# A change to a kernel

A Trainium2 kernel in Tile. Each change is traced through the code before it is run; then its result is given, and at the end why.

## The inputs

From the reference program:

~~~python
D_MODEL = 1024
BATCH = 1
SEQ = 1024
DEPTH = 2
CONV_WIDTH_MIX = D_MODEL // 2
CONV_GROUPS = 8
CONV_K = 3
DIFF_HEADS = 4
DIFF_HEAD_DIM = 64
DIFF_WIDTH = DIFF_HEADS * 2 * DIFF_HEAD_DIM
IN_WIDTH = 3 * CONV_WIDTH_MIX + 3 * DIFF_WIDTH
SPLITS = [CONV_WIDTH_MIX, 2 * CONV_WIDTH_MIX, 3 * CONV_WIDTH_MIX,
          3 * CONV_WIDTH_MIX + DIFF_WIDTH, 3 * CONV_WIDTH_MIX + 2 * DIFF_WIDTH]
Q_BLOCK = 128
ROPE_THETA = 10000.0
SUBLN_EPS = 1e-5
RWKV_HEAD = 64
RWKV_HEADS = D_MODEL // RWKV_HEAD
LORA_DECAY = 64
LORA_AAA = 64
LORA_MV = 32
LORA_GATE = 160
GN_EPS = 64e-5
D_FF = 2816
FFN_CONV_K = 3
DN_ALPHA = (2 * DEPTH) ** 0.25
DN_BETA = (8 * DEPTH) ** -0.25
LN_EPS = 1e-5
N_EVEN = (DEPTH + 1) // 2
N_ODD = DEPTH // 2
kernel_name = 'hybrid_shortconv_diffattn_rwkv7_deepnorm'
~~~

The reference program's inputs, by name, type and shape:

~~~text
x: float32 [1, 1024, 1024]
ev_w_in: float32 [1, 1024, 3072]
ev_conv_w: float32 [1, 3, 512]
ev_lam_q1: float32 [1, 64]
ev_lam_k1: float32 [1, 64]
ev_lam_q2: float32 [1, 64]
ev_lam_k2: float32 [1, 64]
ev_subln_g: float32 [1, 128]
ev_w_out: float32 [1, 1024, 1024]
rw_mix: float32 [1, 6, 1024]
rw_w_r: float32 [1, 1024, 1024]
rw_w_k: float32 [1, 1024, 1024]
rw_w_v: float32 [1, 1024, 1024]
rw_w_o: float32 [1, 1024, 1024]
rw_w0: float32 [1, 1024]
rw_w1: float32 [1, 1024, 64]
rw_w2: float32 [1, 64, 1024]
rw_a0: float32 [1, 1024]
rw_a1: float32 [1, 1024, 64]
rw_a2: float32 [1, 64, 1024]
rw_g1: float32 [1, 1024, 160]
rw_g2: float32 [1, 160, 1024]
rw_k_k: float32 [1, 1024]
rw_k_a: float32 [1, 1024]
rw_r_k: float32 [1, 16, 64]
rw_gn_g: float32 [1, 1024]
rw_gn_b: float32 [1, 1024]
rw_v0: float32 [0, 1024]
rw_v1: float32 [0, 1024, 32]
rw_v2: float32 [0, 32, 1024]
ffn_w_up: float32 [2, 1024, 5632]
ffn_conv_w: float32 [2, 3, 5632]
ffn_conv_b: float32 [2, 5632]
ffn_w_down: float32 [2, 2816, 1024]
ln1_g: float32 [2, 1024]
ln1_b: float32 [2, 1024]
ln2_g: float32 [2, 1024]
ln2_b: float32 [2, 1024]
~~~

## The kernel

This version passes the check below. Parts that the changes do not touch are left out, as marked.

~~~python
import math
from contextlib import ExitStack
import numpy as np
import concourse.bass as bass
import concourse.tile as tile
from concourse import mybir
from concourse._compat import with_exitstack
F32 = mybir.dt.float32
F32R = mybir.dt.float32r
AF = mybir.ActivationFunctionType
ALU = mybir.AluOpType
AX = mybir.AxisListType
P = 128
T = 1024
D = 1024
KT = D // P
FF = 2816
NC = FF // P
ALPHA = 4.0 ** 0.25
LN_EPS = 1e-5
GN_EPS = 64e-5
SUB_EPS = 1e-5
LAM_INIT = 0.8 - 0.6 * math.exp(-0.0)
DECAY_C = math.exp(-0.5)
NEG = -1.0e30
SOLVE_AHEAD = 300
# ... lines 27 to 36 left out
NPAR = _n
class Kern:
    def __init__(self, ctx, tc, ins, out):
# ... lines 40 to 43 left out
        self.pu = ctx.enter_context(tc.tile_pool(name="pu", bufs=40))
        self.pw = ctx.enter_context(tc.tile_pool(name="pw", bufs=6))
        self.pr = ctx.enter_context(tc.tile_pool(name="pr", bufs=2))
        self.ph = ctx.enter_context(tc.tile_pool(name="ph", bufs=2))
        self.ps = ctx.enter_context(tc.tile_pool(name="ps", bufs=4))
        self.pc = ctx.enter_context(tc.tile_pool(name="pc", bufs=1))
        self.pA = ctx.enter_context(tc.tile_pool(name="pA", bufs=2, space=bass.MemoryType.PSUM))
        self.pB = ctx.enter_context(tc.tile_pool(name="pB", bufs=4, space=bass.MemoryType.PSUM))
        self.pd = ctx.enter_context(tc.tile_pool(name="pd", bufs=1, space=bass.MemoryType.DRAM))
        self.par = self.pc.tile([P, NPAR], F32, name="par")
        nc.sync.dma_start(self.par, ins["par"])
        self.ident = self.pc.tile([P, P], F32, name="ident")
        nc.sync.dma_start(self.ident, ins["ident"])
        self.mhalf = self.pc.tile([P, 16], F32, name="mhalf")
        nc.vector.memset(self.mhalf, -0.5)
    def nm(self, s):
        self.uid += 1
        return f"{s}_{self.uid}"
    def U(self, s="u", dt=F32, shape=(P, 1024)):
        return self.pu.tile(list(shape), dt, tag="u", name=self.nm(s))
    def W(self, s="w", dt=F32R):
        return self.pw.tile([P, 1024], dt, tag="w", name=self.nm(s))
    def RAW(self, s="raw"):
        return self.pr.tile([P, 1024], F32, tag="raw", name=self.nm(s))
    def H(self, s="h"):
        return self.ph.tile([P, 512], F32, tag="h", name=self.nm(s))
    def S(self, w, s="s", tag=None, bufs=None):
        kw = {"bufs": bufs} if bufs else {}
        return self.ps.tile([P, w], F32, tag=tag or f"s{w}", name=self.nm(s), **kw)
    def A(self, s="psA"):
        return self.pA.tile([P, 1024], F32, tag="A", name=self.nm(s))
    def B(self, s="psB"):
        return self.pB.tile([P, 512], F32, tag="B", name=self.nm(s))
    def pc_(self, name, i=0):
        o, w = _cols[name]
        return self.par[:, o + i:o + i + 1]
    def split(self, raw, hi, lo):
        self.nc.scalar.copy(hi, raw)
        self.nc.vector.tensor_sub(lo, raw, hi.bitcast(F32))
    def load_split(self, src, alloc, s="w"):
        raw = self.RAW()
        self.nc.sync.dma_start(raw, src)
        hi, lo = alloc(s + "h", F32R), alloc(s + "l", F32R)
        self.split(raw, hi, lo)
        return hi, lo
    def mm3(self, ps, ah, al, bh, bl, first, last):
        nc = self.nc
        nc.tensor.matmul(ps, ah, bh, start=first, stop=False)
        nc.tensor.matmul(ps, ah, bl, start=False, stop=False)
        nc.tensor.matmul(ps, al, bh, start=False, stop=last)
    def split_half(self, src, s="x"):
        t = self.U(s, F32R)
        self.nc.scalar.copy(t[:, :512], src)
        self.nc.vector.tensor_sub(t[:, 512:], src, t[:, :512].bitcast(F32))
        return t
    def col_tile(self, ps, wh, wl, xs, h):
        for kt in range(KT):
            ks = slice(kt * P, kt * P + P)
            x = xs[h][kt]
            self.mm3(ps, wh[:, ks], wl[:, ks], x[:, :512], x[:, 512:], kt == 0, kt == KT - 1)
    def ln_stats(self, r):
        nc = self.nc
        st = self.S(12, "bst")
        for j in range(2):
            nc.vector.bn_stats(st[:, j * 6:j * 6 + 6], r[:, j * 512:j * 512 + 512])
        mv = self.S(2, "mv")
        nc.vector.bn_aggr(mv, st)
        rs = self.S(1, "rstd")
        nc.gpsimd.tensor_scalar(rs, mv[:, 1:2], 1.0, LN_EPS, ALU.mult, ALU.add)
        nc.gpsimd.tensor_tensor(rs, rs, self.mhalf[:, 0:1], op=ALU.pow)
        return mv, rs
    def ln_norm(self, r):
        mv, rs = self.ln_stats(r)
        self.nc.vector.tensor_scalar(r, r, mv[:, 0:1], rs, ALU.subtract, ALU.mult)
        return r
    def bc_row(self, src_row, scale=None):
        t = self.U("bc")
        self.nc.sync.dma_start(t, src_row.broadcast_to([P, D]))
        if scale is not None:
            self.nc.gpsimd.tensor_scalar(t, t, scale, 0.0, ALU.mult, ALU.add)
        return t
    def ln_affine(self, dst, z, gbc, bbc, eng):
        eng.tensor_tensor(dst, z, gbc, op=ALU.mult)
        eng.tensor_tensor(dst, dst, bbc, op=ALU.add)
    def to_channels(self, zs, half, gname, bname, xs=None, xf=None):
        nc = self.nc
        hs = slice(half * 512, half * 512 + 512)
        for kt in range(KT):
# ... lines 132 to 136 left out
            if xs is not None:
# ... lines 138 to 140 left out
                xs[half].append(x)
    def ffn(self, l, xs, acc, tail):
        nc = self.nc
        wup, wdn = self.ins["wup"], self.ins["wdn"]
# ... lines 145 to 223 left out
    def mixer0(self):
        nc, ins = self.nc, self.ins
        xs = [[], []]
        for kt in range(KT):
# ... lines 228 to 233 left out
        mneg = self.pc.tile([P, P], F32, tag="sq", name="mneg")
        ones = self.pc.tile([P, 1], F32, name="ones")
# ... lines 236 to 239 left out
        subg = self.pc.tile([P, 1], F32, name="subg")
# ... lines 241 to 244 left out
        lam = self.pc.tile([P, 4], F32, name="lam")
# ... lines 246 to 256 left out
        def proj_half(w, h):
            ps = self.B("pj")
            self.col_tile(ps, w[0], w[1], xs, h)
            return ps
# ... lines 261 to 319 left out
        def softmax_tile(hd, i, ats, sub):
            L = (i + 1) * P
# ... lines 322 to 386 left out
        def seq(*gens):
            for g in gens:
                yield from g
        def run_all(g):
            for _ in g:
                pass
        run_all(seq(qk_unit(0, 0), qk_unit(0, 1), v_unit(0)))
        for hd in range(4):
# ... lines 395 to 401 left out
    def token_operand(self, fs):
        ys = [[self.split_half(f[:, h * 512:h * 512 + 512], "y") for f in fs] for h in range(2)]
        def get(kt, t):
            y, o = ys[t // 4][kt], (t % 4) * P
            return y[:, o:o + P], y[:, 512 + o:512 + o + P]
        return get
    def rwkv(self, xf):
        nc, ins = self.nc, self.ins
        pc, pd = self.pc, self.pd
        par = self.par
        mixo = _cols["mix"][0]
        der = pc.tile([P, 80], F32, name="der")
# ... lines 414 to 420 left out
        ind = pc.tile([P, 2], F32, name="ind")
        nc.sync.dma_start(ind, ins["ind"])
        blk = pc.tile([P, P], F32, tag="sq", name="blk")
        nc.sync.dma_start(blk, ins["blk"])
        msk = pc.tile([P, P], F32, name="msk")
        nc.sync.dma_start(msk, ins["msk"])
        gc = pc.tile([64, 8, 2, 16], F32, name="gc")
        gateS = [pd.tile([4, P, T], F32, name=f"gateS{i}") for i in range(2)]
        vTS = [pd.tile([P, T], F32, name=f"vTS{i}") for i in range(8)]
        bvS = [pd.tile([4, P, T], F32, name=f"bvS{i}") for i in range(2)]
        vS = pd.tile([8, P, D], F32, name="vS")
        kS = [[pd.tile([4, P, 2, 512], F32, name=f"kS{q}_{i}") for i in range(2)] for q in range(4)]
        def variant(i, kt):
            xm = self.U("xm")
            nc.scalar.activation(xm, xf[kt], AF.Identity, scale=onem(i * 8 + kt))
            nc.vector.scalar_tensor_tensor(xm[:, 1:], xf[kt][:, :T - 1], self.pc_("mix", i * 8 + kt), xm[:, 1:], ALU.mult, ALU.add)
            return xm
# ... lines 438 to 454 left out
        nc.scalar.activation(gf, ga, AF.Tanh, scale=0.5)
# ... lines 456 to 459 left out
        nc.scalar.activation(gf2, gb, AF.Tanh, scale=0.5)
# ... lines 461 to 472 left out
        for ct in range(8):
# ... lines 474 to 495 left out
        def project(i, w, evac):
            xs = [[], []]
            for kt in range(KT):
                xm = variant(i, kt)
                for h in range(2):
                    xs[h].append(self.split_half(xm[:, h * 512:h * 512 + 512], "xv"))
            for ct in range(8):
                wh, wl = self.load_split(w[ct], self.W, "wp")
                ps = self.A("pr")
                for h in range(2):
                    self.col_tile(ps[:, h * 512:h * 512 + 512], wh, wl, xs, h)
                evac(ct, ps)
        def v_evac(ct, ps):
            f = self.U("vT")
            nc.scalar.copy(f, ps)
            nc.sync.dma_start(vTS[ct], f)
            o = self.U("vtok")
            for h in range(2):
                pt = self.B("vt")
                for j in range(4):
                    nc.tensor.transpose(pt[:, j * P:j * P + P], f[:, (h * 4 + j) * P:(h * 4 + j + 1) * P], self.ident)
                nc.scalar.copy(o[:, h * 512:h * 512 + 512], pt)
            nc.sync.dma_start(vS[:, :, ct * P:ct * P + P].rearrange("t p c -> p t c"), o.rearrange("p (t c) -> p t c", c=P))
        project(3, ins["wv"], v_evac)
        rT = []
        def r_evac(ct, ps):
            f = self.U("rT")
            nc.scalar.copy(f, ps)
            rT.append(f)
        project(0, ins["wr"], r_evac)
        def lora2_w(j, lo_first):
            raw = self.RAW()
            nc.sync.dma_start(raw, ins["lo2"][j])
            st, tmp = self.U("l2s", F32R), self.U("l2t", F32R)
            hi, lo = (slice(64, 128), slice(0, 64)) if lo_first else (slice(0, 64), slice(64, 128))
            nc.scalar.copy(tmp, raw)
            nc.scalar.copy(st[hi, :], raw[hi, :])
            nc.vector.tensor_sub(st[lo, :], raw[lo, :], tmp[lo, :].bitcast(F32))
            return st
# ... lines 535 to 537 left out
        nc.sync.dma_start(cmask, ins["cmask"].broadcast_to([P, T]))
        ch = lambda ap: ap.rearrange("p (c s) -> p c s", s=64)
        ch2 = lambda ap: ap.rearrange("p (c a s) -> p c a s", a=2, s=64)
        qac = lambda ap: ap.rearrange("p (q a c s) -> p q a c s", q=2, a=2, s=64)
        qc = lambda ap: ap.rearrange("p (q c s) -> p q c s", q=2, s=64)
        def lora2(st, rows, hi, cs):
            ps = self.A("l2")
            for h in range(2):
                hs = slice(h * 512, h * 512 + 512)
                nc.tensor.matmul(ps[:, hs], st[:, cs], hi[:, hs], start=True, stop=False)
                nc.tensor.matmul(ps[:, hs], st[rows, cs], hid[rows, hs], start=False, stop=True)
            return ps
        def k_evac(ct, psk):
# ... lines 551 to 563 left out
            nc.gpsimd.tensor_scalar(e1, e1, 0.5, 0.5, ALU.mult, ALU.add)
            nc.vector.tensor_tensor_scan(e2, cmask, e1, 0.0, ALU.mult, ALU.add)
            nc.scalar.activation(e1, e2, AF.Exp, scale=-DECAY_C)
            nc.scalar.activation(e2, e2, AF.Exp, scale=DECAY_C)
            for hd in range(2):
                nc.scalar.copy(gc[:, ct, hd, :], ch(e1)[hd * 64:hd * 64 + 64, :, 63])
            pss = self.B("ss")
            for t in range(8):
                nc.tensor.matmul(pss[:, 2 * t:2 * t + 2], sq[:, t * P:t * P + P], ind, start=True, stop=True)
            rs = self.S(16, "krs")
            nc.vector.tensor_scalar(rs, pss[:, :16], 1e-24, None, ALU.max)
# ... lines 575 to 594 left out
            for h in range(2):
                hs = slice(h * 512, h * 512 + 512)
                bv_ = ch2(bk[h])
                nc.vector.scalar_tensor_tensor(bv_[:, :, 0, :], ch(ta[:, hs]), 0.5, ch(e2[:, hs]), ALU.mult, ALU.mult)
                nc.vector.tensor_mul(bv_[:, :, 1, :], ch(kp[:, hs]), ch(e2[:, hs]))
            for h in range(2):
                for qq in range(2):
                    q = 2 * h + qq
                    for o, src in ((0, ar[h]), (1, bk[h])):
                        nc.sync.dma_start(kS[q][ct // 4][ct % 4, :, o], src[:, qq * 512:qq * 512 + 512])
            nc.vector.scalar_tensor_tensor(kp, kp, self.pc_("rk", ct), rT[ct], ALU.mult, ALU.mult)
# ... lines 606 to 614 left out
        ST = self.U("ST")
        nc.vector.memset(ST[0:64, :], 0.0)
        YS = [[pd.tile([P, 1024], F32, name=f"YS{q}_{i}") for i in range(2)] for q in range(4)]
        mbc = [msk[:, j * 64:j * 64 + 64].rearrange("p (o t) -> p o t", o=1).broadcast_to([P, 8, 64]) for j in range(2)]
        def load1(q, g):
            K4 = []
            for j in range(4):
                k4 = self.W("k4", F32)
                nc.sync.dma_start(k4, kS[q][g][j].rearrange("p k c -> p (k c)"))
                K4.append(k4)
            return K4
        def prepare1(q, g, u):
            K4, XS, AR = u["K4"], [], []
            tD = pd.tile([2, 32, 32, 32], F32, name=self.nm("tD"))
            for k in range(2):
                xs, ar = self.U("xs"), self.U("ar")
                for pi in range(2):
                    k4 = K4[2 * k + pi]
                    ps = self.A("am")
                    for hd in range(2):
                        rows = slice(hd * 64, hd * 64 + 64)
                        for c in range(4):
                            o = (hd * 4 + c) * P
                            nc.tensor.matmul(ps[:, o:o + P].rearrange("p (a t) -> p a t", a=2), k4[rows, 512 + c * P:640 + c * P], k4[rows, :512].rearrange("p (a c t) -> p a c t", a=2, t=64)[:, :, c, :], start=True, stop=True)
                    pv = ps.rearrange("p (h a t) -> p h a t", a=2, t=64)
                    for j, dst in ((0, xs), (1, ar)):
                        nc.vector.tensor_mul(dst[:, pi * 512:pi * 512 + 512].rearrange("p (h t) -> p h t", t=64), pv[:, :, j, :], mbc[j])
                    if pi == 0:
                        yield
                xv = xs.rearrange("p (h t) -> p h t", t=64)
                for b in range(2):
                    bs = slice(b * 32, b * 32 + 32)
                    nc.sync.dma_start(tD[b, k * 16:k * 16 + 16].rearrange("h s t -> s h t"), xv[bs, :, bs])
                XS.append(xs)
                AR.append(ar)
                yield
            u["XS"], u["AR"] = XS, AR
            BKT = []
            for k in range(2):
                bt = self.U("bkt")
                pt = self.A("bt")
                for pi in range(2):
                    for c in range(4):
                        o = pi * 512 + c * P
                        nc.tensor.transpose(pt[:, o:o + P], K4[2 * k + pi][:, 512 + c * P:640 + c * P], self.ident)
                nc.scalar.copy(bt, pt)
                BKT.append(bt)
                if k == 0:
                    G = self.U("G")
                    tDf = tD.rearrange("b h s t -> (b h) (s t)")
                    nc.sync.dma_start(G[0:64, :], tDf)
                    nc.sync.dma_start(G[64:128, :], tDf)
                    yield
            u["BKT"] = BKT
            R = self.U("R")
            Gv = G.rearrange("p (s t) -> p s t", t=32)
            Rv = R[:, :512].rearrange("p (j t) -> p j t", t=32)
            for pa in range(2):
                hp = slice(pa * 64, pa * 64 + 64)
                nc.vector.tensor_copy(Rv[hp], G[hp, :].rearrange("p (j a t) -> p j a t", a=2, t=32)[:, :, pa, :])
            for s in range(1, 31):
                nj, nt = (s + 1) // 2, 31 - s
                tv = R[:, 512:512 + nj * nt].rearrange("p (j t) -> p j t", t=nt)
                with self.tc.high_priority(SOLVE_AHEAD):
                    nc.vector.tensor_tensor(tv, Rv[:, :nj, s:s + 1].broadcast_to([P, nj, nt]),
                                            Gv[:, s:s + 1, s + 1:].broadcast_to([P, nj, nt]), op=ALU.mult)
                    nc.vector.tensor_add(Rv[:, :nj, s + 1:], Rv[:, :nj, s + 1:], tv)
                if s % 8 == 0:
                    yield
            for pa in range(2):
                nc.vector.memset(R[pa * 64:pa * 64 + 64, :512][:, pa::34], 1.0)
            nc.vector.tensor_copy(G[:, :512].rearrange("p (t j) -> p t j", j=16), Rv.rearrange("p j t -> p t j"))
            tT = pd.tile([2, 32, 16, 2, 32], F32, name=self.nm("tT"))
            tU = pd.tile([32, 32, 32], F32, name=self.nm("tU"))
            for pa in range(2):
                nc.sync.dma_start(tT[:, :, :, pa, :].rearrange("b h j t -> (b h) j t"), Rv[pa * 64:pa * 64 + 64])
                nc.sync.dma_start(tU[:, :, pa * 16:pa * 16 + 16], G[pa * 64:pa * 64 + 32, :512].rearrange("p (t j) -> p t j", j=16))
            u["tT"], u["tU"] = tT, tU
            yield
        def prepare2(q, g, u):
            XS, tT, tU = u["XS"], u["tT"], u["tU"]
            TT = self.U("TT")
            tv = TT.rearrange("p (h t) -> p h t", t=64)
            for k in range(2):
                nc.gpsimd.memset(tv[64 * k + 32:64 * k + 64, :, 0:32], 0.0)
                for b in range(2):
                    nc.sync.dma_start(tv[64 * k + 32 * b:64 * k + 32 * b + 32, :, b * 32:b * 32 + 32],
                                      tT[b, k * 16:k * 16 + 16].rearrange("h j a t -> (j a) h t"))
                nc.sync.dma_start(XS[k].rearrange("p (h t) -> p h t", t=64)[0:32, :, 0:32],
                                  tU[k * 16:k * 16 + 16].rearrange("h t j -> t h j"))
            u["TT"] = TT
            yield
            for k in range(2):
                pt = self.A("mg")
                r2 = slice(64 * k + 32, 64 * k + 64)
                for hh in range(16):
                    a = XS[k][:, hh * 64:hh * 64 + 64]
                    nc.tensor.matmul(pt[r2, hh * 32:hh * 32 + 32], a[0:32, 32:64], a[0:32, 0:32], start=True, stop=True)
                pm = self.H("pm")
                nc.vector.tensor_copy(pm[r2, :].rearrange("p (h j a) -> p h j a", a=2, j=16), pt[r2, :512].rearrange("p (h a j) -> p h j a", a=2, j=16))
                for hh in range(16):
                    nc.tensor.matmul(pt[0:32, 512 + hh * 32:544 + hh * 32], pm[r2, hh * 32:hh * 32 + 32], TT[r2, hh * 64 + 32:hh * 64 + 64], start=True, stop=True)
                nc.scalar.copy(tv[64 * k:64 * k + 32, :, 32:64], pt[0:32, 512:].rearrange("p (h t) -> p h t", t=32))
                yield
            for k in range(2):
                xv = XS[k].rearrange("p (i h t) -> p i h t", i=2, h=2)
                for hd in range(2):
                    nc.sync.dma_start(xv[0:64, :, hd], kS[q][g][2 * k:2 * k + 2, hd * 64:hd * 64 + 64, 0, 0:256].rearrange("i p t -> p i t"))
            SV, UV = [], []
            for k in range(2):
                sv, uv = self.U("sv"), self.U("uv")
                for t in (sv, uv):
                    nc.sync.dma_start(t[64:128, :].rearrange("p (a v) -> p a v", a=2),
                                      vS[2 * q + k, :, g * 512:g * 512 + 512].rearrange("(a s) v -> s a v", a=2))
                SV.append(sv)
                UV.append(uv)
            u["SV"], u["UV"] = SV, UV
            RB = []
            for hd in range(2):
                rb = self.U("rb")
                nc.sync.dma_start(rb[0:64, :].rearrange("p (i t) -> p i t", i=4),
                                  kS[q][g][:, hd * 64:hd * 64 + 64, 0, 256:512].rearrange("i p t -> p i t"))
                RB.append(rb)
            u["RB"] = RB
            yield
        def recur(q, g, u, pump, late):
            XS, AR, TT, BKT, RB, SV, UV = (u[n] for n in ("XS", "AR", "TT", "BKT", "RB", "SV", "UV"))
            O = self.U("O")
            nc.scalar.copy(SV[0][0:64, 0:512], ST[0:64, g * 512:g * 512 + 512])
            po = [None]
            def heads(sg, c):
                return [(i, hd, (i * 8 + hd * 4 + c) * 64, (c % 2) * 512 + sg * 256 + (i * 2 + hd) * 64) for i in range(2) for hd in range(2)]
            def output(c, sg):
                k, cc = c // 2, c % 2
                if cc == 0 and sg == 0:
                    po[0] = self.B("po")
                for n, (i, hd, o, vo) in enumerate(heads(sg, c)):
                    out = po[0][cc * 64:cc * 64 + 64, sg * 256 + n * 64:sg * 256 + n * 64 + 64]
                    ro = (2 * sg + i) * 256 + c * 64
                    nc.tensor.matmul(out, AR[sg][:, o:o + 64], UV[k][:, vo:vo + 64], start=True, stop=False)
                    nc.tensor.matmul(out, RB[hd][0:64, ro:ro + 64], SV[k][0:64, vo:vo + 64], start=False, stop=True)
                if cc == 1 and sg == 1:
                    nc.scalar.copy(O[:, k * 512:k * 512 + 512], po[0])
            for c in range(4):
                k, cc = c // 2, c % 2
                pss, xss = [], []
                for sg in range(2):
                    ps = self.B("sq")
                    rr = slice(sg * 64, sg * 64 + 64)
                    for n, (i, hd, o, vo) in enumerate(heads(sg, c)):
                        nc.tensor.matmul(ps[rr, n * 64:n * 64 + 64], XS[sg][:, o:o + 64], SV[k][:, vo:vo + 64], start=True, stop=True)
                    xs = self.S(256, "xs")
                    nc.scalar.copy(xs[rr, :], ps[rr, 0:256])
                    pss.append(ps)
                    xss.append(xs)
                late[0]()
                pump(3 * c)
                for sg in range(2):
                    rr = slice(sg * 64, sg * 64 + 64)
                    cols = slice(cc * 512 + sg * 256, cc * 512 + sg * 256 + 256)
                    for n, (i, hd, o, vo) in enumerate(heads(sg, c)):
                        nc.tensor.matmul(pss[sg][0:64, 256 + n * 64:320 + n * 64], TT[rr, o:o + 64], xss[sg][rr, n * 64:n * 64 + 64], start=True, stop=True)
                    nc.scalar.copy(UV[k][0:64, cols], pss[sg][0:64, 256:512])
                late[1]()
                pump(3 * c + 1)
                for sg in range(2):
                    cols = slice(cc * 512 + sg * 256, cc * 512 + sg * 256 + 256)
                    for n, (i, hd, o, vo) in enumerate(heads(sg, c)):
                        ob = i * 512 + c * P + hd * 64
                        nc.tensor.matmul(pss[sg][0:64, n * 64:n * 64 + 64], BKT[sg][:, ob:ob + 64], UV[k][:, vo:vo + 64], start=True, stop=True)
                    sm = self.S(256, "sm")
                    nc.vector.tensor_add(sm[0:64, :], pss[sg][0:64, 0:256], SV[k][0:64, cols])
                    if c < 3:
                        k2, c2 = (c + 1) // 2, (c + 1) % 2
                        dst = SV[k2][0:64, c2 * 512 + sg * 256:c2 * 512 + sg * 256 + 256]
                    else:
                        dst = ST[0:64, g * 512 + sg * 256:g * 512 + sg * 256 + 256]
                    gcv = gc[:, 4 * g + 2 * sg:4 * g + 2 * sg + 2, :, 4 * q + c:4 * q + c + 1].rearrange("p a h o -> p (a h) o").broadcast_to([64, 4, 64])
                    nc.vector.tensor_tensor(dst.rearrange("p (h v) -> p h v", v=64), sm[0:64, :].rearrange("p (h v) -> p h v", v=64), gcv, op=ALU.mult)
                late = [lambda c=c: output(c, 0), lambda c=c: output(c, 1)]
                pump(3 * c + 2)
            return O, late
        def finish(q, g, O):
# ... lines 798 to 807 left out
            Y = self.U("Y")
# ... lines 809 to 811 left out
            nc.vector.tensor_scalar(vr, vr, 1.0 / 64, GN_EPS, ALU.mult, ALU.add)
            nc.gpsimd.tensor_tensor(vr, vr, self.mhalf, op=ALU.pow)
            nc.gpsimd.tensor_tensor(Ov, Ov, bc(vr), op=ALU.mult)
            yield
            for j in range(2):
                pt = self.B("yt")
                for pi in range(2):
                    for k in range(2):
                        pr = 2 * j + pi
                        nc.tensor.transpose(pt[:, pi * 256 + k * P:pi * 256 + k * P + P], O[:, k * 512 + pr * P:k * 512 + pr * P + P], self.ident)
                for pi in range(2):
                    pr = 2 * j + pi
                    kt = 4 * g + pr
                    nc.scalar.activation(Y[:, pr * 256:pr * 256 + 256], pt[:, pi * 256:pi * 256 + 256], AF.Identity, scale=self.pc_("gng", kt), bias=self.pc_("gnb", kt))
                yield
            nc.gpsimd.tensor_tensor(Y, Y, bv, op=ALU.add)
            nc.gpsimd.tensor_tensor(Y, Y, gt, op=ALU.mult)
            nc.sync.dma_start(YS[q][g], Y)
            yield
        def drain(gen, n=1000, box=None):
            for _ in range(n):
                try:
                    next(gen)
                except StopIteration as e:
                    return e.value
        units = [(q, g) for q in range(4) for g in range(2)]
        n_u = len(units)
        U_ = [{} for _ in range(n_u)]
        none = iter(())
        p1 = lambda i: prepare1(*units[i], U_[i]) if i < n_u else none
        p2 = lambda i: prepare2(*units[i], U_[i]) if i < n_u else none
        def ld(i):
            if i < n_u:
                U_[i]["K4"] = load1(*units[i])
        ld(0)
        drain(p1(0))
        ld(1)
        drain(p2(0))
        drain(p1(1))
        ld(2)
        tail, late = none, [lambda: None] * 2
        for i, (q, g) in enumerate(units):
            g1, g2, tl = p1(i + 2), p2(i + 1), tail
            def pump(step):
                if step in (0, 5, 6, 7):
                    drain(g2, 1)
                if step in (0, 1, 2, 3, 4, 7, 8, 9, 10):
                    drain(g1, 1)
                if step == 8:
                    ld(i + 3)
                if step in (1, 3, 9, 10, 11):
                    drain(tl, 1)
            O, late = recur(q, g, U_[i], pump, late)
            drain(tl)
            drain(g2)
# ... lines 867 to 871 left out
        hl = [[self.load_split(YS[q][g], self.U, "yh") for g in range(2)] for q in range(4)]
        def get(kt, t):
            h, l = hl[t // 2][kt // 4]
            o = (kt % 4) * 256 + (t % 2) * P
            return h[:, o:o + P], l[:, o:o + P]
        return get
def build(tc, ins, out, stop=None):
    with ExitStack() as ctx:
        k = Kern(ctx, tc, ins, out)
        nc = k.nc
        def res_tail(alpha, tail):
            def f(t, r, dh, ps):
                ds_ = slice(dh * 512, dh * 512 + 512)
                nc.vector.scalar_tensor_tensor(r[:, ds_], r[:, ds_], alpha, ps, ALU.mult, ALU.add)
                if dh == 1:
                    tail(t, r)
            return f
# ... lines 889 to 901 left out
        r1["spill"] = [k.pd.tile([P, D], F32, name=f"resS{t}") for t in range(8)]
        k.ffn(0, r0["xs"], r0["acc"], tail)
        y1 = k.rwkv(r1["xf"])
        tail, r2 = k.make_tail("l2g", "l2b", (ins["lng"][2:3, :], ins["lnb"][2:3, :]), "hl")
# ... lines 906 to 912 left out
def pack(inputs):
# ... lines 914 to 917 left out
    o["xT"] = np.ascontiguousarray(x.T).reshape(KT, P, T)
    def cols(w):
        n = w.shape[1] // P
        return np.ascontiguousarray(w.reshape(KT, P, n, P).transpose(2, 1, 0, 3)).reshape(n, P, KT * P)
# ... lines 922 to 928 left out
    def lo1(w, reps):
        w = np.concatenate([w] * reps, axis=1)
        w = np.concatenate([w, w[:, :P - w.shape[1]]], axis=1) if w.shape[1] < P else w
        return np.ascontiguousarray(w.reshape(KT, P, P).transpose(1, 0, 2)).reshape(P, KT * P)
# ... lines 933 to 937 left out
    def put(name, a):
        a = np.asarray(a).reshape(-1, P).T
        c, w = _cols[name]
        assert a.shape[1] == w, (name, a.shape)
        par[:, c:c + w] = a
# ... lines 943 to 974 left out
def kernel(**inputs):
    import concourse.bacc as bacc
    from concourse.bass_utils import run_bass_kernel_spmd
    arrays = pack(inputs)
    nc = bacc.Bacc("TRN2", target_bir_lowering=False, num_devices=1)
    ins = {n: nc.dram_tensor(n, a.shape, mybir.dt.from_np(a.dtype), kind="ExternalInput").ap() for n, a in arrays.items()}
    out = nc.dram_tensor("out", (T, D), F32, kind="ExternalOutput").ap()
    with tile.TileContext(nc) as tc:
        build(tc, ins, out)
    r = run_bass_kernel_spmd(nc, [arrays], core_ids=[0])
    return r.results[0]["out"].reshape(1, T, D)
~~~

## The check

Each version is built for the chip and then run in the instruction-level simulator with its race detector on. The run must end, and the outputs must be finite and agree with the reference within bounds. A version can fail by a data race, a semaphore race, a deadlock, NaN or inf, wrong values, a read of memory that it has not written, or a refusal by the build. The simulator fills memory that was never written with NaN and refuses most reads of bytes that still belong to an earlier tile. Tile gives a tile its slot at its first write; tiles of one tag take their slots in the order in which the code first writes them, while other ready work may be reordered; a deadlock over slots is found when the kernel is built.

## Change 1, to the kernel above

~~~diff
--- before.py
+++ after.py
@@ -23,7 +23,6 @@
 LAM_INIT = 0.8 - 0.6 * math.exp(-0.0)
 DECAY_C = math.exp(-0.5)
 NEG = -1.0e30
-SOLVE_AHEAD = 300
 _cols = {}
 _n = 0
 for _name, _w in (
@@ -424,7 +423,7 @@
         nc.sync.dma_start(blk, ins["blk"])
         msk = pc.tile([P, P], F32, name="msk")
         nc.sync.dma_start(msk, ins["msk"])
-        gc = pc.tile([64, 8, 2, 16], F32, name="gc")
+        gc = pc.tile([P, 2, 2, 2, 16], F32, name="gc")
         gateS = [pd.tile([4, P, T], F32, name=f"gateS{i}") for i in range(2)]
         vTS = [pd.tile([P, T], F32, name=f"vTS{i}") for i in range(8)]
         bvS = [pd.tile([4, P, T], F32, name=f"bvS{i}") for i in range(2)]
@@ -540,6 +539,7 @@
         ch2 = lambda ap: ap.rearrange("p (c a s) -> p c a s", a=2, s=64)
         qac = lambda ap: ap.rearrange("p (q a c s) -> p q a c s", q=2, a=2, s=64)
         qc = lambda ap: ap.rearrange("p (q c s) -> p q c s", q=2, s=64)
+        half = lambda h: slice(h * 64, h * 64 + 64)
         def lora2(st, rows, hi, cs):
             ps = self.A("l2")
             for h in range(2):
@@ -566,7 +566,7 @@
             nc.scalar.activation(e1, e2, AF.Exp, scale=-DECAY_C)
             nc.scalar.activation(e2, e2, AF.Exp, scale=DECAY_C)
             for hd in range(2):
-                nc.scalar.copy(gc[:, ct, hd, :], ch(e1)[hd * 64:hd * 64 + 64, :, 63])
+                nc.scalar.copy(gc[half(ct % 4 // 2), ct // 4, ct % 2, hd, :], ch(e1)[hd * 64:hd * 64 + 64, :, 63])
             pss = self.B("ss")
             for t in range(8):
                 nc.tensor.matmul(pss[:, 2 * t:2 * t + 2], sq[:, t * P:t * P + P], ind, start=True, stop=True)
@@ -595,8 +595,9 @@
             for h in range(2):
                 hs = slice(h * 512, h * 512 + 512)
                 bv_ = ch2(bk[h])
-                nc.vector.scalar_tensor_tensor(bv_[:, :, 0, :], ch(ta[:, hs]), 0.5, ch(e2[:, hs]), ALU.mult, ALU.mult)
-                nc.vector.tensor_mul(bv_[:, :, 1, :], ch(kp[:, hs]), ch(e2[:, hs]))
+                fb = ct % 4 // 2
+                nc.vector.scalar_tensor_tensor(bv_[:, :, fb, :], ch(ta[:, hs]), 0.5, ch(e2[:, hs]), ALU.mult, ALU.mult)
+                nc.vector.tensor_mul(bv_[:, :, 1 - fb, :], ch(kp[:, hs]), ch(e2[:, hs]))
             for h in range(2):
                 for qq in range(2):
                     q = 2 * h + qq
@@ -613,81 +614,65 @@
             nc.sync.dma_start(bvS[ct // 4][ct % 4], vf)
         project(2, ins["wk"], k_evac)
         ST = self.U("ST")
-        nc.vector.memset(ST[0:64, :], 0.0)
+        nc.vector.memset(ST[:, 0:512], 0.0)
         YS = [[pd.tile([P, 1024], F32, name=f"YS{q}_{i}") for i in range(2)] for q in range(4)]
         mbc = [msk[:, j * 64:j * 64 + 64].rearrange("p (o t) -> p o t", o=1).broadcast_to([P, 8, 64]) for j in range(2)]
-        def load1(q, g):
-            K4 = []
+        def prepare1(q, g, u):
+            XS, AR, BKT = [], [], []
+            tD = pd.tile([2, 32, 32, 32], F32, name=self.nm("tD"))
             for j in range(4):
+                s, i = j // 2, j % 2
+                if i == 0:
+                    xs, ar, bt = self.U("xs"), self.U("ar"), self.U("bkt")
                 k4 = self.W("k4", F32)
                 nc.sync.dma_start(k4, kS[q][g][j].rearrange("p k c -> p (k c)"))
-                K4.append(k4)
-            return K4
-        def prepare1(q, g, u):
-            K4, XS, AR = u["K4"], [], []
-            tD = pd.tile([2, 32, 32, 32], F32, name=self.nm("tD"))
-            for k in range(2):
-                xs, ar = self.U("xs"), self.U("ar")
-                for pi in range(2):
-                    k4 = K4[2 * k + pi]
-                    ps = self.A("am")
-                    for hd in range(2):
-                        rows = slice(hd * 64, hd * 64 + 64)
-                        for c in range(4):
-                            o = (hd * 4 + c) * P
-                            nc.tensor.matmul(ps[:, o:o + P].rearrange("p (a t) -> p a t", a=2), k4[rows, 512 + c * P:640 + c * P], k4[rows, :512].rearrange("p (a c t) -> p a c t", a=2, t=64)[:, :, c, :], start=True, stop=True)
-                    pv = ps.rearrange("p (h a t) -> p h a t", a=2, t=64)
-                    for j, dst in ((0, xs), (1, ar)):
-                        nc.vector.tensor_mul(dst[:, pi * 512:pi * 512 + 512].rearrange("p (h t) -> p h t", t=64), pv[:, :, j, :], mbc[j])
-                    if pi == 0:
-                        yield
-                xv = xs.rearrange("p (h t) -> p h t", t=64)
-                for b in range(2):
-                    bs = slice(b * 32, b * 32 + 32)
-                    nc.sync.dma_start(tD[b, k * 16:k * 16 + 16].rearrange("h s t -> s h t"), xv[bs, :, bs])
-                XS.append(xs)
-                AR.append(ar)
+                ps = self.A("am")
+                for hd in range(2):
+                    rows = half(hd)
+                    for c in range(4):
+                        o = (hd * 4 + c) * P
+                        nc.tensor.matmul(ps[:, o:o + P].rearrange("p (a t) -> p a t", a=2), k4[rows, 512 + c * P:640 + c * P], k4[rows, :512].rearrange("p (a c t) -> p a c t", a=2, t=64)[:, :, c, :], start=True, stop=True)
+                pv = ps.rearrange("p (h a t) -> p h a t", a=2, t=64)
+                for a, dst in ((0, xs), (1, ar)):
+                    nc.vector.tensor_mul(dst[:, i * 512:i * 512 + 512].rearrange("p (h t) -> p h t", t=64), pv[:, :, a, :], mbc[a])
+                pt = self.B("bt")
+                for c in range(4):
+                    nc.tensor.transpose(pt[:, c * P:c * P + P], k4[:, 512 + c * P:640 + c * P], self.ident)
+                nc.scalar.copy(bt[:, i * 512:i * 512 + 512], pt)
+                if i == 1:
+                    xv = xs.rearrange("p (h t) -> p h t", t=64)
+                    for b in range(2):
+                        nc.sync.dma_start(tD[b, s * 16:s * 16 + 16].rearrange("h s t -> s h t"), xv[s * 64 + b * 32:s * 64 + b * 32 + 32, :, b * 32:b * 32 + 32])
+                    XS.append(xs)
+                    AR.append(ar)
+                    BKT.append(bt)
                 yield
-            u["XS"], u["AR"] = XS, AR
-            BKT = []
-            for k in range(2):
-                bt = self.U("bkt")
-                pt = self.A("bt")
-                for pi in range(2):
-                    for c in range(4):
-                        o = pi * 512 + c * P
-                        nc.tensor.transpose(pt[:, o:o + P], K4[2 * k + pi][:, 512 + c * P:640 + c * P], self.ident)
-                nc.scalar.copy(bt, pt)
-                BKT.append(bt)
-                if k == 0:
-                    G = self.U("G")
-                    tDf = tD.rearrange("b h s t -> (b h) (s t)")
-                    nc.sync.dma_start(G[0:64, :], tDf)
-                    nc.sync.dma_start(G[64:128, :], tDf)
-                    yield
-            u["BKT"] = BKT
+            u["XS"], u["AR"], u["BKT"] = XS, AR, BKT
+            G = self.U("G")
+            tDf = tD.rearrange("b h s t -> (b h) (s t)")
+            nc.sync.dma_start(G[0:64, :], tDf)
+            nc.sync.dma_start(G[64:128, :], tDf)
+            yield
             R = self.U("R")
             Gv = G.rearrange("p (s t) -> p s t", t=32)
             Rv = R[:, :512].rearrange("p (j t) -> p j t", t=32)
             for pa in range(2):
-                hp = slice(pa * 64, pa * 64 + 64)
-                nc.vector.tensor_copy(Rv[hp], G[hp, :].rearrange("p (j a t) -> p j a t", a=2, t=32)[:, :, pa, :])
-            for s in range(1, 31):
-                nj, nt = (s + 1) // 2, 31 - s
+                nc.vector.tensor_copy(Rv[half(pa)], G[half(pa), :].rearrange("p (j a t) -> p j a t", a=2, t=32)[:, :, pa, :])
+            for r in range(1, 31):
+                nj, nt = (r + 1) // 2, 31 - r
                 tv = R[:, 512:512 + nj * nt].rearrange("p (j t) -> p j t", t=nt)
-                with self.tc.high_priority(SOLVE_AHEAD):
-                    nc.vector.tensor_tensor(tv, Rv[:, :nj, s:s + 1].broadcast_to([P, nj, nt]),
-                                            Gv[:, s:s + 1, s + 1:].broadcast_to([P, nj, nt]), op=ALU.mult)
-                    nc.vector.tensor_add(Rv[:, :nj, s + 1:], Rv[:, :nj, s + 1:], tv)
-                if s % 8 == 0:
+                nc.vector.tensor_tensor(tv, Rv[:, :nj, r:r + 1].broadcast_to([P, nj, nt]),
+                                        Gv[:, r:r + 1, r + 1:].broadcast_to([P, nj, nt]), op=ALU.mult)
+                nc.vector.tensor_add(Rv[:, :nj, r + 1:], Rv[:, :nj, r + 1:], tv)
+                if r in (8, 16):
                     yield
             for pa in range(2):
-                nc.vector.memset(R[pa * 64:pa * 64 + 64, :512][:, pa::34], 1.0)
+                nc.vector.memset(R[half(pa), :512][:, pa::34], 1.0)
             nc.vector.tensor_copy(G[:, :512].rearrange("p (t j) -> p t j", j=16), Rv.rearrange("p j t -> p t j"))
             tT = pd.tile([2, 32, 16, 2, 32], F32, name=self.nm("tT"))
             tU = pd.tile([32, 32, 32], F32, name=self.nm("tU"))
             for pa in range(2):
-                nc.sync.dma_start(tT[:, :, :, pa, :].rearrange("b h j t -> (b h) j t"), Rv[pa * 64:pa * 64 + 64])
+                nc.sync.dma_start(tT[:, :, :, pa, :].rearrange("b h j t -> (b h) j t"), Rv[half(pa)])
                 nc.sync.dma_start(tU[:, :, pa * 16:pa * 16 + 16], G[pa * 64:pa * 64 + 32, :512].rearrange("p (t j) -> p t j", j=16))
             u["tT"], u["tU"] = tT, tU
             yield
@@ -695,102 +680,94 @@
             XS, tT, tU = u["XS"], u["tT"], u["tU"]
             TT = self.U("TT")
             tv = TT.rearrange("p (h t) -> p h t", t=64)
-            for k in range(2):
-                nc.gpsimd.memset(tv[64 * k + 32:64 * k + 64, :, 0:32], 0.0)
+            for s in range(2):
+                nc.gpsimd.memset(tv[64 * s + 32:64 * s + 64, :, 0:32], 0.0)
                 for b in range(2):
-                    nc.sync.dma_start(tv[64 * k + 32 * b:64 * k + 32 * b + 32, :, b * 32:b * 32 + 32],
-                                      tT[b, k * 16:k * 16 + 16].rearrange("h j a t -> (j a) h t"))
-                nc.sync.dma_start(XS[k].rearrange("p (h t) -> p h t", t=64)[0:32, :, 0:32],
-                                  tU[k * 16:k * 16 + 16].rearrange("h t j -> t h j"))
+                    nc.sync.dma_start(tv[64 * s + 32 * b:64 * s + 32 * b + 32, :, b * 32:b * 32 + 32],
+                                      tT[b, s * 16:s * 16 + 16].rearrange("h j a t -> (j a) h t"))
+                nc.sync.dma_start(XS[s].rearrange("p (h t) -> p h t", t=64)[s * 64:s * 64 + 32, :, 0:32],
+                                  tU[s * 16:s * 16 + 16].rearrange("h t j -> t h j"))
             u["TT"] = TT
             yield
-            for k in range(2):
-                pt = self.A("mg")
-                r2 = slice(64 * k + 32, 64 * k + 64)
-                for hh in range(16):
-                    a = XS[k][:, hh * 64:hh * 64 + 64]
-                    nc.tensor.matmul(pt[r2, hh * 32:hh * 32 + 32], a[0:32, 32:64], a[0:32, 0:32], start=True, stop=True)
-                pm = self.H("pm")
-                nc.vector.tensor_copy(pm[r2, :].rearrange("p (h j a) -> p h j a", a=2, j=16), pt[r2, :512].rearrange("p (h a j) -> p h j a", a=2, j=16))
-                for hh in range(16):
-                    nc.tensor.matmul(pt[0:32, 512 + hh * 32:544 + hh * 32], pm[r2, hh * 32:hh * 32 + 32], TT[r2, hh * 64 + 32:hh * 64 + 64], start=True, stop=True)
-                nc.scalar.copy(tv[64 * k:64 * k + 32, :, 32:64], pt[0:32, 512:].rearrange("p (h t) -> p h t", t=32))
-                yield
-            for k in range(2):
-                xv = XS[k].rearrange("p (i h t) -> p i h t", i=2, h=2)
-                for hd in range(2):
-                    nc.sync.dma_start(xv[0:64, :, hd], kS[q][g][2 * k:2 * k + 2, hd * 64:hd * 64 + 64, 0, 0:256].rearrange("i p t -> p i t"))
+            pt = self.A("mg")
+            pm = self.H("pm")
+            lo = [slice(64 * s, 64 * s + 32) for s in range(2)]
+            hi = [slice(64 * s + 32, 64 * s + 64) for s in range(2)]
+            for h in range(16):
+                for s in range(2):
+                    a = XS[s][:, h * 64:h * 64 + 64]
+                    nc.tensor.matmul(pt[hi[s], h * 32:h * 32 + 32], a[lo[s], 32:64], a[lo[s], 0:32], start=True, stop=True)
+            for s in range(2):
+                nc.vector.tensor_copy(pm[hi[s], :].rearrange("p (h j a) -> p h j a", a=2, j=16), pt[hi[s], :512].rearrange("p (h a j) -> p h j a", a=2, j=16))
+            yield
+            for h in range(16):
+                for s in range(2):
+                    nc.tensor.matmul(pt[lo[s], 512 + h * 32:544 + h * 32], pm[hi[s], h * 32:h * 32 + 32], TT[hi[s], h * 64 + 32:h * 64 + 64], start=True, stop=True)
+            for s in range(2):
+                nc.scalar.copy(tv[lo[s], :, 32:64], pt[lo[s], 512:].rearrange("p (h t) -> p h t", t=32))
+            yield
             SV, UV = [], []
-            for k in range(2):
+            RB = self.U("rb")
+            for s in range(2):
+                pairs = kS[q][g][2 * s:2 * s + 2, :, 0, :].rearrange("i (h p) t -> p (i h) t", h=2)
+                nc.sync.dma_start(XS[s][half(s), :].rearrange("p (n t) -> p n t", n=4), pairs[:, :, 0:256])
                 sv, uv = self.U("sv"), self.U("uv")
                 for t in (sv, uv):
-                    nc.sync.dma_start(t[64:128, :].rearrange("p (a v) -> p a v", a=2),
-                                      vS[2 * q + k, :, g * 512:g * 512 + 512].rearrange("(a s) v -> s a v", a=2))
+                    nc.sync.dma_start(t[half(1 - s), :].rearrange("p (c v) -> p c v", c=4),
+                                      vS[2 * q:2 * q + 2, :, g * 512 + s * 256:g * 512 + s * 256 + 256].rearrange("t (a s) v -> s (t a) v", a=2))
+                nc.sync.dma_start(RB[half(s), :].rearrange("p (n t) -> p n t", n=4), pairs[:, :, 256:512])
                 SV.append(sv)
                 UV.append(uv)
-            u["SV"], u["UV"] = SV, UV
-            RB = []
-            for hd in range(2):
-                rb = self.U("rb")
-                nc.sync.dma_start(rb[0:64, :].rearrange("p (i t) -> p i t", i=4),
-                                  kS[q][g][:, hd * 64:hd * 64 + 64, 0, 256:512].rearrange("i p t -> p i t"))
-                RB.append(rb)
-            u["RB"] = RB
+            u["SV"], u["UV"], u["RB"] = SV, UV, RB
             yield
         def recur(q, g, u, pump, late):
             XS, AR, TT, BKT, RB, SV, UV = (u[n] for n in ("XS", "AR", "TT", "BKT", "RB", "SV", "UV"))
             O = self.U("O")
-            nc.scalar.copy(SV[0][0:64, 0:512], ST[0:64, g * 512:g * 512 + 512])
+            for s in range(2):
+                nc.scalar.copy(SV[s][half(s), 0:256], ST[half(s), g * 256:g * 256 + 256])
             po = [None]
-            def heads(sg, c):
-                return [(i, hd, (i * 8 + hd * 4 + c) * 64, (c % 2) * 512 + sg * 256 + (i * 2 + hd) * 64) for i in range(2) for hd in range(2)]
-            def output(c, sg):
+            heads = [(n, s, half(s), n // 2, n % 2) for n in range(4) for s in range(2)]
+            def output(c, part):
                 k, cc = c // 2, c % 2
-                if cc == 0 and sg == 0:
+                if cc == 0 and part == 0:
                     po[0] = self.B("po")
-                for n, (i, hd, o, vo) in enumerate(heads(sg, c)):
-                    out = po[0][cc * 64:cc * 64 + 64, sg * 256 + n * 64:sg * 256 + n * 64 + 64]
-                    ro = (2 * sg + i) * 256 + c * 64
-                    nc.tensor.matmul(out, AR[sg][:, o:o + 64], UV[k][:, vo:vo + 64], start=True, stop=False)
-                    nc.tensor.matmul(out, RB[hd][0:64, ro:ro + 64], SV[k][0:64, vo:vo + 64], start=False, stop=True)
-                if cc == 1 and sg == 1:
+                for n in (2 * part, 2 * part + 1):
+                    outs = [po[0][half(s), cc * 256 + n * 64:cc * 256 + n * 64 + 64] for s in range(2)]
+                    vo = c * 256 + n * 64
+                    for s in range(2):
+                        o = ((n // 2) * 8 + (n % 2) * 4 + c) * 64
+                        nc.tensor.matmul(outs[s], AR[s][:, o:o + 64], UV[s][:, vo:vo + 64], start=True, stop=False)
+                    for s in range(2):
+                        nc.tensor.matmul(outs[s], RB[half(s), n * 256 + c * 64:n * 256 + c * 64 + 64], SV[s][half(s), vo:vo + 64], start=False, stop=True)
+                if cc == 1 and part == 1:
                     nc.scalar.copy(O[:, k * 512:k * 512 + 512], po[0])
             for c in range(4):
-                k, cc = c // 2, c % 2
-                pss, xss = [], []
-                for sg in range(2):
-                    ps = self.B("sq")
-                    rr = slice(sg * 64, sg * 64 + 64)
-                    for n, (i, hd, o, vo) in enumerate(heads(sg, c)):
-                        nc.tensor.matmul(ps[rr, n * 64:n * 64 + 64], XS[sg][:, o:o + 64], SV[k][:, vo:vo + 64], start=True, stop=True)
-                    xs = self.S(256, "xs")
-                    nc.scalar.copy(xs[rr, :], ps[rr, 0:256])
-                    pss.append(ps)
-                    xss.append(xs)
+                cols = slice(c * 256, c * 256 + 256)
+                ps = self.B("sq")
+                for n, s, F, i, hd in heads:
+                    o = (i * 8 + hd * 4 + c) * 64
+                    nc.tensor.matmul(ps[F, n * 64:n * 64 + 64], XS[s][:, o:o + 64], SV[s][:, c * 256 + n * 64:c * 256 + n * 64 + 64], start=True, stop=True)
+                xs = self.S(256, "xs")
+                nc.scalar.copy(xs, ps[:, 0:256])
                 late[0]()
                 pump(3 * c)
-                for sg in range(2):
-                    rr = slice(sg * 64, sg * 64 + 64)
-                    cols = slice(cc * 512 + sg * 256, cc * 512 + sg * 256 + 256)
-                    for n, (i, hd, o, vo) in enumerate(heads(sg, c)):
-                        nc.tensor.matmul(pss[sg][0:64, 256 + n * 64:320 + n * 64], TT[rr, o:o + 64], xss[sg][rr, n * 64:n * 64 + 64], start=True, stop=True)
-                    nc.scalar.copy(UV[k][0:64, cols], pss[sg][0:64, 256:512])
+                for n, s, F, i, hd in heads:
+                    o = (i * 8 + hd * 4 + c) * 64
+                    nc.tensor.matmul(ps[F, 256 + n * 64:320 + n * 64], TT[F, o:o + 64], xs[F, n * 64:n * 64 + 64], start=True, stop=True)
+                for s in range(2):
+                    nc.scalar.copy(UV[s][half(s), cols], ps[half(s), 256:512])
                 late[1]()
                 pump(3 * c + 1)
-                for sg in range(2):
-                    cols = slice(cc * 512 + sg * 256, cc * 512 + sg * 256 + 256)
-                    for n, (i, hd, o, vo) in enumerate(heads(sg, c)):
-                        ob = i * 512 + c * P + hd * 64
-                        nc.tensor.matmul(pss[sg][0:64, n * 64:n * 64 + 64], BKT[sg][:, ob:ob + 64], UV[k][:, vo:vo + 64], start=True, stop=True)
-                    sm = self.S(256, "sm")
-                    nc.vector.tensor_add(sm[0:64, :], pss[sg][0:64, 0:256], SV[k][0:64, cols])
-                    if c < 3:
-                        k2, c2 = (c + 1) // 2, (c + 1) % 2
-                        dst = SV[k2][0:64, c2 * 512 + sg * 256:c2 * 512 + sg * 256 + 256]
-                    else:
-                        dst = ST[0:64, g * 512 + sg * 256:g * 512 + sg * 256 + 256]
-                    gcv = gc[:, 4 * g + 2 * sg:4 * g + 2 * sg + 2, :, 4 * q + c:4 * q + c + 1].rearrange("p a h o -> p (a h) o").broadcast_to([64, 4, 64])
-                    nc.vector.tensor_tensor(dst.rearrange("p (h v) -> p h v", v=64), sm[0:64, :].rearrange("p (h v) -> p h v", v=64), gcv, op=ALU.mult)
+                for n, s, F, i, hd in heads:
+                    o = i * 512 + c * P + hd * 64
+                    nc.tensor.matmul(ps[F, n * 64:n * 64 + 64], BKT[s][:, o:o + 64], UV[s][:, c * 256 + n * 64:c * 256 + n * 64 + 64], start=True, stop=True)
+                sm = self.S(256, "sm")
+                for s in range(2):
+                    F = half(s)
+                    nc.vector.tensor_add(sm[F, :], ps[F, 0:256], SV[s][F, cols])
+                    dst = SV[s][F, c * 256 + 256:c * 256 + 512] if c < 3 else ST[F, g * 256:g * 256 + 256]
+                    gcv = gc[F, g, :, :, 4 * q + c:4 * q + c + 1].rearrange("p a h o -> p (a h) o").broadcast_to([64, 4, 64])
+                    nc.vector.tensor_tensor(dst.rearrange("p (h v) -> p h v", v=64), sm[F, :].rearrange("p (h v) -> p h v", v=64), gcv, op=ALU.mult)
                 late = [lambda c=c: output(c, 0), lambda c=c: output(c, 1)]
                 pump(3 * c + 2)
             return O, late
@@ -813,16 +790,15 @@
             nc.gpsimd.tensor_tensor(vr, vr, self.mhalf, op=ALU.pow)
             nc.gpsimd.tensor_tensor(Ov, Ov, bc(vr), op=ALU.mult)
             yield
-            for j in range(2):
+            for i in range(2):
                 pt = self.B("yt")
-                for pi in range(2):
-                    for k in range(2):
-                        pr = 2 * j + pi
-                        nc.tensor.transpose(pt[:, pi * 256 + k * P:pi * 256 + k * P + P], O[:, k * 512 + pr * P:k * 512 + pr * P + P], self.ident)
-                for pi in range(2):
-                    pr = 2 * j + pi
+                for c in range(4):
+                    nc.tensor.transpose(pt[:, c * P:c * P + P], O[:, c * 256 + i * P:c * 256 + i * P + P], self.ident)
+                for s in range(2):
+                    pr = 2 * s + i
                     kt = 4 * g + pr
-                    nc.scalar.activation(Y[:, pr * 256:pr * 256 + 256], pt[:, pi * 256:pi * 256 + 256], AF.Identity, scale=self.pc_("gng", kt), bias=self.pc_("gnb", kt))
+                    nc.scalar.activation(Y[:, pr * 256:pr * 256 + 256].rearrange("p (c t) -> p c t", t=64), pt.rearrange("p (c s t) -> p c s t", s=2, t=64)[:, :, s, :],
+                                         AF.Identity, scale=self.pc_("gng", kt), bias=self.pc_("gnb", kt))
                 yield
             nc.gpsimd.tensor_tensor(Y, Y, bv, op=ALU.add)
             nc.gpsimd.tensor_tensor(Y, Y, gt, op=ALU.mult)
@@ -840,25 +816,17 @@
         none = iter(())
         p1 = lambda i: prepare1(*units[i], U_[i]) if i < n_u else none
         p2 = lambda i: prepare2(*units[i], U_[i]) if i < n_u else none
-        def ld(i):
-            if i < n_u:
-                U_[i]["K4"] = load1(*units[i])
-        ld(0)
         drain(p1(0))
-        ld(1)
         drain(p2(0))
         drain(p1(1))
-        ld(2)
         tail, late = none, [lambda: None] * 2
         for i, (q, g) in enumerate(units):
             g1, g2, tl = p1(i + 2), p2(i + 1), tail
             def pump(step):
                 if step in (0, 5, 6, 7):
                     drain(g2, 1)
-                if step in (0, 1, 2, 3, 4, 7, 8, 9, 10):
+                if step in (0, 1, 2, 3, 4, 7, 8, 9):
                     drain(g1, 1)
-                if step == 8:
-                    ld(i + 3)
                 if step in (1, 3, 9, 10, 11):
                     drain(tl, 1)
             O, late = recur(q, g, U_[i], pump, late)
~~~

### Trace

1. The hunks, in order.
 - `SOLVE_AHEAD` is removed.
 - `gc` goes from [64,8,2,16] to [P,2,2,2,16], 512 bytes per partition.
 - `half` is added.
 - The `gc` write in `k_evac` is re-indexed.
 - The b and k slots of `bk` swap where `ct % 4 // 2 == 1`.
 - `ST` memset covers all partitions and 512 columns.
 - `load1` goes; `prepare1` loads `k4` itself, transposes into a B tile, and loses `high_priority`.
 - `prepare2`: side s lives on partitions 64s; one "mg" tile and one `pm`; `SV`, `UV`, `XS`, `RB` are refilled in a new layout.
 - `recur`: one "sq" bank per chunk, with side s on `half(s)`.
 - `finish`: the transposes are re-indexed.
 - The driver loses `ld`, and g1 loses step 10.

2. Names. `SOLVE_AHEAD` and `load1` have no printed use left. `half` is defined in `rwkv` before `k_evac` and the later closures run. In `prepare2`, `lo` and `hi` are local lists. `output` takes `half`, `po`, `AR` by closure, and `c` is a parameter. Closed.

3. Does the slot swap agree with its readers? For ct=6: j=2, s=1, fb=1, so b goes to slot 1 and k to slot 0. In `prepare1` the stationary `k4[rows, 512 + c * P:640 + c * P]` puts k on output rows 0:64 and b on rows 64:128 for s=1. The source `xv[s * 64 + b * 32:...]` takes b rows 64:96 and 96:128. For s=0 the rows are 0:64 as before. `bt` has the same row order, since the same 128 columns are transposed. The lines shown read `bk` only through the `kS` DMA.

4. Does the mask still fit? `mbc[a]` is read by partition, and s=1 exchanges the halves. The `msk` data comes from `pack`, which is left out. In the printed algebra the a-side product (xs) serves b and k alike, and the r-side (ar) likewise: `UV` stacks u and v with one plus sign. Causality therefore gives both halves the same triangle. The values themselves are not printed; nothing shown makes them differ.

5. Generator steps. `prepare1` yields after j=0..3 (4), after G (1), after r=8 and 16 (2), and at the end (1): 8. The pump gives g1 steps 0,1,2,3,4,7,8,9, also 8, so `u["tT"]` is set in step 9. `prepare2` yields after TT, after each mg half and at the end: 4, against steps 0,5,6,7. `p2(i+1)` therefore starts after `p1(i+1)` has set its entries an iteration earlier. At startup everything is drained in order.

6. The inverse merge. The b=0 diagonal goes through `tU` to `XS[s]` rows 64s..64s+32, columns 0:32; the off-diagonal block is in the same rows, columns 32:64. Matmul operands start at 0 and 64, outputs at 32 and 96. `pm` and `TT` operands then start at 32 and 96, outputs at 0 and 64. `pm` is read only at `hi[s]`, the rows written. `TT` gets its lower-left zeros by memset, its diagonals by DMA and its upper right from `pt[lo[s], 512:]`, so all 64 rows of each side are written before `recur`.

7. Do the alternating s=0 and s=1 matmuls collide in one bank? Different row tiles write one bank: (0,32) and (64,96) in the merge, (0,0) and (64,64) for `TT[F]` and `RB[half(s)]`. The Trainium skill's PSUM page quotes AWS that different row tiles may not write one bank at once, while its measured error is for one bank and one quadrant, and each bank in each partition is a separate RAM. Here s=0 and s=1 never share a quadrant: 1 against 3, 0 against 2, and 0-1 against 2-3. Measured ground closes it, AWS's wider sentence does not; some risk stays.

8. Accumulation bits in `po`. For n=0: `AR[0]` start on quadrants 0-1, `AR[1]` start on 2-3, then the two `RB` adds. The PSUM page of the Trainium skill gives the start's clearing range as bank times quadrants written, so the s=1 start leaves the s=0 group alone. n=1 starts only after n=0 has ended in both. In "sq", every group is a single start/stop matmul, and overwriting columns 0:256 for the third phase comes after `scalar.copy(xs, ps[:, 0:256])`, ordered by Tile.

9. Refill layouts. `pairs` merges (i h): strides 131072 and 65536 elements, so i is twice h and the merge is legal; n=i*2+hd. Its 256-column blocks match `o=(i*8+hd*4+c)*64 = n*256+c*64`. `vS` merges (t a) with 131072 and 65536, giving c=2t+a; the column is c*256+n*64, as `vo` reads. `RB` is read at `n*256+c*64`, rows `half(s)`, facing the state rows of `SV[s]`. Partitions come from dim 0 on the SBUF side throughout.

10. Does `recur` read anything unwritten? c=0: `SV[0][0:64,0:256]` and `SV[1][64:128,0:256]` come from `ST`, which is memset over 128 rows; v fills the other halves. The u rows are written before the `BKT` matmul. c=1 reads state columns 256:512, written by `dst` at c=0; c=3 writes `ST[F, g*256:...]`, within 0:512. `late` for c runs during c+1 and reads chunk c columns of `SV`, which `dst` no longer touches. No gap.

11. Decay. Write: `gc[half(ct%4//2), ct//4, ct%2, hd, :]`, 16 chunks. All (s,g,i,hd) arise over ct=0..7. Read: `gc[F, g, :, :, 4q+c]` flattens to n=i*2+hd with key rows on F. `sm`, `ps`, `SV` and `gcv` all start at 64s, so the VectorE inputs share a start quadrant, and the add takes one PSUM input. Good.

12. Output mapping. O row is s*64+t, column c*256+n*64+v. Per-head statistics over groups of 64 are indifferent to which head sits where (part of `finish` is left out). The transpose of c*256+i*128 gives rows hd*64+v, columns c*128+s*64+t. `pt`'s (c s t) view at s goes to Y at pr*256+c*64+t with pr=2s+i, matching the earlier pr and time order.

13. Slots. U tiles per unit fall by one (`rb`). At pump(0) `bt` joins early: previous unit about 8, current 13, next 8 plus TT, ST, and 3 new, about 34 of 40. At the later peak current 13, next 12, next-but-one 8, tail 2, ST 1: 36, below what the old layout needed. W needs one `k4` at a time against 6. B holds `po`, one "sq" and transient "bt" or "yt" within 4, where two "sq" stood before. "mg" spans steps 5 and 6, between which no g1 step asks for an A tile. No cycle appears.

14. Removing the priority changes only schedule; DVE data dependencies are still tracked.

15. Weighing: every remapped index met its reader. The riskiest new access is the alternation of two row tiles in one PSUM bank, closed by the disjoint quadrants `half(0)` and `half(1)`; the unseen `msk` is next. The forecast is a pass.

Verdict before the run: it passes the check (chance of passing: 83 in 100).

### Result

The version passed the check.

## Why change 1 passed

A near version failed with a data race:

~~~text
PsumBankConflict: PSUM bank conflict (core 0): PE WRITE(po_1811_11865) and the earlier PE WRITE(po_1811_11865) both use PSUM bank 5, partitions 64-95, and nothing orders them: the earlier instruction is PE instruction #7404 and engine PE is only synchronized with PE instructions through #7388. PSUM collision: two Tensor Engine matmuls from different row tiles (stationary operands at SBUF partitions 64 and 0, tiling mode 64x64) write the same PSUM bank quadrant (partitions 64-127 and 64-127) without ordering. The PE array runs different row tiles of one tiling mode concurrently; on trn2 this is NRT error 1004 (PSUM_COLLISION) at 4 or more fp32 columns per matmul and silently wrong sums at 1-2 [cut]
~~~

From that version to this one (the hunks that bear on the fault; 2 others are left out):

~~~diff
--- before.py
+++ after.py
@@ -736,5 +733,5 @@
                     po[0] = self.B("po")
                 for n in (2 * part, 2 * part + 1):
-                    outs = [po[0][half(cc ^ s), s * 256 + n * 64:s * 256 + n * 64 + 64] for s in range(2)]
+                    outs = [po[0][half(s), cc * 256 + n * 64:cc * 256 + n * 64 + 64] for s in range(2)]
                     vo = c * 256 + n * 64
                     for s in range(2):
~~~

The easiest place to break is `output`, where `RB[half(s), ...]` puts the second matmul on row tile 0 or 64 while both sides share the bank of `po`. What keeps it right is `outs = [po[0][half(s), cc * 256 + n * 64:...]`: side s always writes partitions 64s to 64s+63, so each quadrant of `po` receives 64-row matmuls from one row tile only, for both values of `cc`.

The near version had `half(cc ^ s)` with columns `s * 256 + n * 64`. At cc=0, side 1 (row 64) wrote partitions 64-127; at cc=1, side 0 (row 0) wrote the same partitions of the same tile. The message names those row tiles and those partitions. The pair is likely one `RB` matmul of each chunk; the message gives no source line.

The deciding rule is in the message and in the Trainium skill's PSUM page: two TensorE writes from different row tiles of one tiling mode into one bank and quadrant collide when nothing orders them; in the near version the columns were even disjoint. Disjoint quadrants are measured as separate for two different engines.

The kernel before the change used `RB[hd][0:64, ...]` for every head, so only one row tile reached `po`. The merge and `TT[F]` matmuls likewise give each quadrant one row tile per bank.

The trace in hindsight. The forecast was right. Step 7 decided it: it named the `RB[half(s)]` row tiles and closed the hazard by "s=0 and s=1 never share a quadrant", which holds for every `cc` and is what the near version lost. Step 7's "Measured ground closes it" goes too far: the clean runs on different quadrants of one bank pair two different engines. Step 4 rested on the left-out `msk` data, step 12 partly on `finish`, and the count of the tail's U tiles in step 13 on unseen lines. The run settles the mask values and the slots for this build. On a chip this version was not run; step 7's remaining doubt about AWS's wider sentence stays open.

To carry over. When matmuls are moved onto several row tiles that share a PSUM tile, list for each bank and quadrant every row tile that writes it over the tile's whole life, across chunks as well as within one call.
